# Two-layer transformer trunk with linear and stick-breaking attention and routed experts

A Trainium2 kernel in raw Bass, and a series of changes to it. Each change is traced through the code, then its result is given.

SP streams weight blocks into raw slots. For each block ACT's `split` writes a rounded high part, DVE's `split` writes the remainder, and PE multiplies with three matmuls per product, so `raw_loaded`, `hi_done`, `lo_done` and `blk_used` count the blocks through the four engines. Layer 0 runs gated linear attention and layer 1 runs stick-breaking attention on 16 heads, staged in pairs by Pool. After each, a router picks experts, Pool gathers token rows, the expert blocks run in hardware loops with overflow tiles behind them, and DVE adds the weighted results to `h`. Every engine has its own program, and only semaphore counts order one engine against another.

## The inputs

The reference program's inputs, by name, type and shape:

~~~text
x: float32 [1, 512, 1024]
a_norm: float32 [1, 1024]
a_w_in: float32 [1, 1024, 3088]
a_w_gk2: float32 [1, 16, 512]
a_b_gk2: float32 [1, 512]
a_o_norm: float32 [1, 256]
a_w_out: float32 [1, 1024, 1024]
kv_norm: float32 [1024]
w_kv: float32 [1024, 2048]
b_norm: float32 [1, 1024]
b_w_q: float32 [1, 1024, 1024]
b_w_out: float32 [1, 1024, 1024]
m_norm: float32 [2, 1024]
m_w_group: float32 [2, 1024, 4]
m_b_group: float32 [2, 4]
m_w_expert: float32 [2, 1024, 16]
m_b_expert: float32 [2, 16]
m_w_gate: float32 [2, 16, 1024, 512]
m_w_up: float32 [2, 16, 1024, 512]
m_w_down: float32 [2, 16, 512, 1024]
final_norm: float32 [1024]
~~~

## The kernel

This version passes the check below. Parts that the changes do not touch are left out, as marked.

~~~python
from contextlib import ExitStack
import concourse.bass as bass
import numpy as np
from concourse import mybir
F32 = mybir.dt.float32
F32R = mybir.dt.float32r
BF16 = mybir.dt.bfloat16
I32 = mybir.dt.int32
U32 = mybir.dt.uint32
ALU = mybir.AluOpType
ACT = mybir.ActivationFunctionType
AX = mybir.AxisListType
P = 128
D = 1024
T = 512
NT = T // P
KT = D // P
EPS = 1e-6
LAYERS = 2
GH, DK, DV, RANK, CHUNK = 4, 128, 256, 16, 64
GATE_NORM = 16.0
QK = GH * DK
GK0 = 2 * QK + D
G0 = GK0 + RANK
NCH = T // CHUNK
SH, SD = 16, 64
ZW = [T - P * i for i in range(NT)]
ZO = [0, T, 2 * T, 2 * T - P]
ZC = 2 * T + 2 * P
ZPARTS = [slice(T, ZC), slice(0, T)]
ZBLOCKS = [(1, 3, 2), (0,)]
NG, EG = 4, 4
NE = NG * EG
F = 512
NR = NG + NE
CAP = 96
MAX_OVER = 10
TILES = NE + MAX_OVER
ROWS = TILES * CAP
STEPS_OVER = (T - 1) // CAP
BK = 4
BN = 512
BW = BK * BN
RAW, RAW_E = 4, 6
SPLIT, SPLIT_E = 2, 4
A_BLOCKS = 16
E_BLOCKS = 6
L_BLOCKS = A_BLOCKS + NE * E_BLOCKS
SMALL = 9
class Chain:
    def __init__(self, eng, sem):
        self.eng, self.sem, self.n = eng, sem, 0
    def __call__(self, *instructions):
        for ins in instructions:
            ins.then_inc(self.sem, 1)
        self.n = self.n + len(instructions)
        self.eng.wait_ge(self.sem, self.n)
def trunk(nc, x, a_norm, a_w_in, a_w_gk2, a_b_gk2, a_o_norm, a_w_out, kv_norm, w_kv, b_norm, b_w_q,
          b_w_out, m_norm, m_w_group, m_b_group, m_w_expert, m_b_expert, m_w_gate, m_w_up, m_w_down,
          final_norm, out):
    with ExitStack() as ctx:
        def sb(name, shape, dt=F32):
            return ctx.enter_context(nc.sbuf_tensor(name, shape, dt))
        def sem(name):
            return ctx.enter_context(nc.semaphore(name))
        rows = nc.dram_tensor("normed_rows", [T, D], F32).ap()
        table = nc.dram_tensor("output_table", [ROWS, D], F32).ap()
# ... lines 68 to 103 left out
        over = sb("over", [1, MAX_OVER + 1], I32)
        def region(start, width):
            return pad[:, start:start + width]
        raw_slots = [raw[:, s, :] for s in range(RAW)] + [
# ... lines 108 to 120 left out
        onorm = region(14336, DV)
        sg = region(0, 4096).rearrange("p (i n) -> p i n", i=NT)
        cum = xn[:, 0:2, :].rearrange("p a (b t) -> p (a b) t", b=2)
        kT1 = region(0, 4096).rearrange("p (q t) -> p q t", q=KT)
        qT1 = region(4096, 4096).rearrange("p (q t) -> p q t", q=KT)
        kst = region(12288, 2 * T).rearrange("p (b t) -> p b t", b=2)
        qst = region(12288 + 2 * T, 2 * T).rearrange("p (b t) -> p b t", b=2)
        xnf = xn[:, :, :].rearrange("p i n -> p (i n)")
        vst = xnf[:, 2 * ZC:2 * ZC + 2 * T].rearrange("p (b i e) -> p b i e", b=2, i=NT)
        zt = [xnf[:, 0:ZC], xnf[:, ZC:2 * ZC]]
        wt = [raw[:, 0, 0:ZC], raw[:, 1, 0:ZC]]
        xg = pad[0:CAP, 0:2 * D].rearrange("p (b n) -> p b n", b=2)
        sil = pad[0:CAP, 2048:2048 + F]
# ... lines 134 to 165 left out
        over_cmp, over_f = scratch(MAX_OVER, NE), scratch(MAX_OVER + 1)
        logitsT = pad[0:NR, 9216:9216 + T]
        desc4 = sb("desc4", [P, NG])
        desc16 = sb("desc16", [P, NE])
        caps = sb("caps", [P, STEPS_OVER])
        index = sb("index", [P, CAP])
        token_id = sb("token_id", [P, NT])
        one16 = sb("one16", [P, NE])
        sel_b = sb("sel_b", [P, NT, NE], BF16)
        ps = ctx.enter_context(nc.psum_tensor("ps", [P, 8, 512], F32))
        psf = ps[:, :, :].rearrange("p b n -> p (b n)")
        def sems(names):
            return {n: sem(n) for n in names.split()}
# ... lines 179 to 181 left out
        A = sems("small_loaded hi_done act_chain ssq_done rs_first xT_hi_done panel_out lr_hi_done "
                 "gate_ln gate_exp ktok_out o_out r_hi_done group_exp second_exp z_exp z_ln L_hi_done "
                 "weights_done oT_hi_done logits_out router_loaded rows_stored")
        V = sems("lo_done dve_chain gains_out ms_ready diag_ready xn_ready xT_lo_done h_added lr_lo_done lr_out gates_in "
                 "gate_abs gate_cum q_dec k_inv gate_toend k_toend att_out state_done og_ready r_lo_done "
                 "group_diff second_diff sel_ready places_ready tokens_ready pos_ready combined z_abs L_done L_lo_done oT_lo_done")
        M = sems("gains_tr blk_used xT_tr lr_done gates_done ktok_tr att_done upd_done inter_done logits_done logits_tr "
                 "ranks_done lists_done z_done sums_done av_done")
        G = sems("consts pool_chain masked sg_ready staged gain_loaded zeroed over_ended")
# ... lines 191 to 194 left out
        E = expert_sems("first")
        O = [expert_sems(f"over{l}") for l in range(LAYERS)]
        OW = [{n: sem(f"over{l}_w_{n}") for n in "loaded hi lo used".split()}
# ... lines 198 to 200 left out
        def number(c, g=0):
            return 12 * g + c
        def expert_part(c):
            return c % L_BLOCKS - A_BLOCKS, c // L_BLOCKS
        def raw_slot(c):
            e = expert_part(c)[0]
            return e % RAW_E if e >= 0 else (e + A_BLOCKS) % RAW
# ... lines 208 to 221 left out
        def panel(w, col, k0):
            return w[k0 * P:(k0 + BK) * P, col:col + BN].rearrange("(k p) n -> p k n", p=P)
# ... lines 224 to 230 left out
        def expert_block(layer, kind, e, half):
            w = {"g": m_w_gate, "u": m_w_up, "d": m_w_down}[kind][layer]
            w = w[bass.ds(e, 1), :, :].rearrange("o k n -> (o k) n")
            if kind == "d":
                return w[:, half * BN:(half + 1) * BN].rearrange("(k p) n -> p k n", p=P)
            return w[half * BK * P:(half + 1) * BK * P, :].rearrange("(k p) n -> p k n", p=P)
        def blocks_of(layer):
            return layer * L_BLOCKS + A_BLOCKS
        PAIRS = (NE - 2) // 2
        LAST = 4 + E_BLOCKS * (NE - 2)
        def panel_banks(p):
            return slice(4 * (p % 2), 4 * (p % 2) + 4)
        def z_of(r):
            return psf[:, 1536 * r:1536 * r + ZC]
# ... lines 245 to 263 left out
        def _(sp):
            def load(src, c, g=0):
                if raw_before(c) >= 0:
                    sp.wait_ge(V["lo_done"], number(raw_before(c) + 1, g))
                sp.dma_start(raw_slots[raw_slot(c)].rearrange("p (k n) -> p k n", k=BK),
                             src).then_inc(raw_loaded[raw_slot(c)], 16)
            for i in range(NT):
                sp.dma_start(h[:, i, :], x[0, i * P:(i + 1) * P, :]).then_inc(x_loaded[i], 16)
            sp.wait_ge(A["small_loaded"], 16 * SMALL)
            for layer in range(LAYERS):
                for n, src in enumerate(streams[layer]):
                    load(src, layer * L_BLOCKS + n)
                B = blocks_of(layer)
                for n, (kind, half) in enumerate((k, f) for k in "gu" for f in (0, 1)):
                    if layer and n == 0:
                        sp.wait_ge(M["av_done"], SH)
                    load(expert_block(layer, kind, 0, half), B + n)
                sp.wait_ge(A["rows_stored"], 16 * NT * (layer + 1))
                for half in (0, 1):
                    load(expert_block(layer, "g", 1, half), B + 4 + half)
                sp.wait_ge(E["x_loaded0"], 16 * (8 * layer + 1))
                def step(e, c, g=0, last=False):
                    for n, (kind, d) in enumerate((("u", 0), ("d", -1), ("d", 0) if last else ("g", 1))):
                        for half in (0, 1):
                            load(expert_block(layer, kind, e + d, half), c + 2 * n + half, g)
                with sp.Fori(0, PAIRS) as g:
                    for k in range(2):
                        step(2 * g + (k + 1), B + 6 + E_BLOCKS * k, g)
                step(NE - 1, B + LAST + 2, last=True)
            for i in range(NT):
                sp.wait_ge(V["xn_ready"], NT * 2 + i + 1)
                sp.dma_start(out[0, i * P:(i + 1) * P, :], xn[:, i, :]).then_inc(out_stored, 16)
            sp.wait_ge(out_stored, 16 * NT)
        @block.scalar
        def _(act):
            def split(c, g=0):
                act.wait_ge(raw_loaded[raw_slot(c)], raw_loads(c, g))
                if split_before(c) >= 0:
                    act.wait_ge(M["blk_used"], number(split_before(c) + 1, g))
                se.copy(hi_slots[split_slot(c)], raw_slots[raw_slot(c)]).then_inc(A["hi_done"], 1)
            loads = [(lr_raw[:, :, :], a_w_in[0, :, GK0:GK0 + RANK].rearrange("(k p) r -> p k r", p=P))]
            loads += [(gain_rows[KT * n:KT * (n + 1), :], g.rearrange("(k p) -> k p", p=P))
# ... lines 306 to 327 left out
            def norm_squares(event):
                for i in range(NT):
                    wait_h(act, event, i)
                    if event == 0 and i == NT - 1:
                        act.wait_ge(V["gains_out"], 1)
                    se.activation(psf[:, D * i:D * (i + 1)], h[:, i, :], ACT.Square,
                                  accum_out=ss[:, i:i + 1]).then_inc(A["ssq_done"], 1)
                rsqrt_first(NT)
            def transposed_hi(turn, gain_no=None):
                for k in range(KT):
                    act.wait_ge(M["xT_tr"], KT * turn + k + 1)
                    if gain_no is None:
                        se.copy(xT_hi[:, k, :], ps[:, k % 4, :]).then_inc(A["xT_hi_done"], 1)
                    else:
                        n = KT * gain_no + k
                        se.activation(xT_hi[:, k, :], ps[:, k % 4, :], ACT.Copy,
                                      scale=gainT[:, n:n + 1]).then_inc(A["xT_hi_done"], 1)
            def panel_out(p, last_block, dst, func=ACT.Copy, scale=1.0):
                act.wait_ge(M["blk_used"], last_block + 1)
                se.activation(dst, ps[:, panel_banks(p), :], func, scale=scale).then_inc(A["panel_out"], 1)
            LN_EXP = "natural_log_exp_and_others"
            se.preload_act_table_set(LN_EXP)
            norm_squares(0)
            act.wait_ge(A["small_loaded"], 16 * SMALL)
            se.copy(lr_hi, lr_raw[:, :, :]).then_inc(A["lr_hi_done"], 1)
            split(0)
            split(1)
            transposed_hi(0, 0)
            load_small(router_loads, A["router_loaded"])
            act.wait_ge(V["gate_abs"], 1)
            se.activation(cum, cum, ACT.Exp, scale=-1.0).then_inc(A["gate_ln"], 1)
# ... lines 359 to 377 left out
            act.wait_ge(M["ktok_tr"], 1)
            se.copy(gate, ps[:, 0:4, :]).then_inc(A["ktok_out"], 1)
            for i in range(NT):
                act.wait_ge(M["inter_done"], 2 * i + 1)
                se.copy(xn[:, i, :], psf[:, 2048 + 1024 * (i % 2):3072 + 1024 * (i % 2)]).then_inc(A["o_out"], 1)
            rsqrt_first(NT * GH)
            for p in (4, 5):
                split(2 * p + 2)
                panel_out(p, 2 * p + 1, sg[:, :, (p - 4) * BN:(p - 3) * BN], ACT.Silu)
                split(2 * p + 3)
            transposed_hi(1)
            for n in range(A_BLOCKS - 2, A_BLOCKS + 1):
                split(n)
            def x_hi(S, i):
                for f in (0, 1):
                    act.wait_ge(S["x_tr"], 2 * i + (f + 1))
                    se.copy(xg_hi[:, 4 * f:4 * f + 4, :],
                            ps[:, 4 + f, 0:4 * CAP].rearrange("p (k c) -> p k c", k=4)).then_inc(S["x_hi"], 1)
# ... lines 396 to 399 left out
            def h_hi(S, i):
                act.wait_ge(S["h_tr"], i + 1)
                se.copy(ht_hi, ps[:, 6, 0:BK * CAP].rearrange("p (k c) -> p k c", k=BK)).then_inc(S["h_hi"], 1)
            def y_out(S, i, reuse=True):
                if reuse:
                    act.wait_ge(S["y_stored"], 16 * i)
                se.copy(y_sb, psf[0:CAP, 1024:2048]).then_inc(S["y_out"], 1)
            def experts(layer):
                B, I = blocks_of(layer), NE * layer
                split(B + 2)
                split(B + 3)
                x_hi(E, I)
                split(B + 4)
                split(B + 5)
                silu(E, I, layer > 0)
                split(B + 6)
                split(B + 7)
                x_hi(E, I + 1)
                h_hi(E, I)
                def step(i, c, g, more):
                    split(c + 4, g)
                    split(c + 5, g)
                    silu(E, i)
                    split(c + 6, g)
                    split(c + 7, g)
                    if more:
                        x_hi(E, i + 1)
                        split(c + 8, g)
                        split(c + 9, g)
                    else:
                        act.wait_ge(M["blk_used"], number(c + 6, g))
                    y_out(E, i - 1, not (isinstance(i, int) and i == 1))
                    h_hi(E, i)
                for k in range(2):
                    step(I + 1 + k, B + 4 + E_BLOCKS * k, 0, True)
                with act.Fori(1, PAIRS) as g:
                    for k in range(2):
                        step(2 * g + (I + 1 + k), B + 4 + E_BLOCKS * k, g, True)
                step(I + NE - 1, B + LAST, 0, False)
                act.wait_ge(M["blk_used"], B + NE * E_BLOCKS)
                y_out(E, I + NE - 1)
                S, W = O[layer], OW[layer]
                def tile(j):
                    act.wait_ge(S["turn"], j + 1)
                    e = act.value_load(over[0:1, bass.ds(j, 1)], min_val=0, max_val=NE - 1)
                    x_hi(S, j)
                    for b, (kind, half) in enumerate((k, f) for k in "gud" for f in (0, 1)):
                        if b:
                            act.wait_ge(W["lo"], 6 * j + b)
                        act.dma_start(over_raw.rearrange("p (k n) -> p k n", k=BK),
                                      expert_block(layer, kind, e, half)).then_inc(W["loaded"], 16)
                        act.wait_ge(W["loaded"], 96 * j + 16 * (b + 1))
                        if b >= SPLIT:
                            act.wait_ge(W["used"], 6 * j + (b - SPLIT + 1))
                        se.copy(w_hi[:, b % SPLIT, :], over_raw).then_inc(W["hi"], 1)
                        if b == 3:
                            silu(S, j, False)
                            h_hi(S, j)
                    act.wait_ge(W["used"], 6 * j + 6)
                    y_out(S, j, False)
                over_loop(act, layer, tile)
            def router_weights(layer):
                act.wait_ge(A["router_loaded"], 16 * len(router_loads))
                se.copy(r_hi[:, :, :], r_raw[:, layer, :, :]).then_inc(A["r_hi_done"], 1)
            def router(layer):
                act.wait_ge(M["logits_done"], layer + 1)
                se.copy(logitsT, ps[0:NR, 7, :]).then_inc(A["logits_out"], 1)
                for i in range(NT):
                    act.wait_ge(V["xn_ready"], NT * layer + i + 1)
                    act.dma_start(rows[i * P:(i + 1) * P, :], xn[:, i, :]).then_inc(A["rows_stored"], 16)
                act.wait_ge(V["group_diff"], layer + 1)
                se.activation(gd, gd, ACT.Exp).then_inc(A["group_exp"], 1)
                act.wait_ge(V["second_diff"], layer + 1)
                se.activation(ex, dd, ACT.Exp).then_inc(A["second_exp"], 1)
            se.preload_act_table_set(LN_EXP)
            router_weights(0)
            norm_squares(1)
            split(A_BLOCKS + 1)
            transposed_hi(2, 1)
            router(0)
            experts(0)
            B = L_BLOCKS
            split(B)
            se.preload_act_table_set(LN_EXP)
            norm_squares(2)
            split(B + 1)
            transposed_hi(3, 2)
            for q, dst in enumerate((kT1[:, 0:4, :], kT1[:, 4:8, :], v[:, :, 0:BN], v[:, :, BN:2 * BN])):
                split(B + 2 * q + 2)
                panel_out(8 + q, B + 2 * q + 1, dst)
                split(B + 2 * q + 3)
            transposed_hi(4, 3)
# ... lines 492 to 501 left out
            def L_hi(hd, r):
                for p, cols in enumerate(ZPARTS):
                    act.wait_ge(V["L_done"], 2 * hd + (p + 1))
                    se.copy(s_hi[:, cols], zt[r][:, cols]).then_inc(A["L_hi_done"], 1)
            def weights(hd, r, reuse=True):
                if reuse:
# ... lines 508 to 511 left out
            def oT_hi(q, b):
                act.wait_ge(M["av_done"], 2 * q + 2)
                se.copy(xT_hi[:, bass.ds(q, 1), :].rearrange("p o t -> p (o t)"), ps[:, 6 + b, :]).then_inc(A["oT_hi_done"], 1)
            softplus(0, 0)
            L_hi(0, 0)
            softplus(1, 1)
            def head(hd, r, pair, reuse=True, more=2):
                weights(hd, r % 2, reuse)
                if more > 0:
                    L_hi(hd + 1, (r + 1) % 2)
                if more > 1:
                    softplus(hd + 2, r % 2)
                if r % 2:
                    oT_hi(pair, r // 2)
            for hd in range(4):
                head(hd, hd, hd // 2, hd >= 2)
            with act.Fori(1, 3) as g:
                for r in range(4):
                    head(4 * g + r, r, 2 * g + r // 2)
            for hd in range(12, 16):
                head(hd, hd - 12, hd // 2, more=15 - hd)
            for n in range(A_BLOCKS - 2, A_BLOCKS + 1):
                split(B + n)
            router_weights(1)
            norm_squares(3)
            split(B + A_BLOCKS + 1)
            transposed_hi(5, 4)
            router(1)
            experts(1)
            se.preload_act_table_set(LN_EXP)
            norm_squares(4)
        @block.vector
        def _(dve):
            link = Chain(dve, V["dve_chain"])
            def split(c, g=0):
                dve.wait_ge(A["hi_done"], number(c + 1, g))
                ve.tensor_tensor(lo_slots[split_slot(c)], raw_slots[raw_slot(c)], hi_slots[split_slot(c)],
                                 ALU.subtract).then_inc(V["lo_done"], 1)
            norms = [0]
            def refine(width):
# ... lines 552 to 558 left out
            def norm_scale(event):
                dve.wait_ge(A["ssq_done"], NT * (event + 1))
                ve.tensor_scalar(ms[:, 0:NT], ss[:, 0:NT], 1.0 / D, EPS, ALU.mult, ALU.add).then_inc(V["ms_ready"], 1)
                refine(NT)
            def diagonals():
                for i in range(NT):
                    ve.tensor_scalar(diag[:, i, :], ident[:, :], rstd[:, i:i + 1], None, ALU.mult).then_inc(V["diag_ready"], 1)
# ... lines 566 to 570 left out
            def transposed_lo(turn, gain_no=None):
                for k in range(KT):
                    dve.wait_ge(A["xT_hi_done"], KT * turn + k + 1)
                    if gain_no is None:
                        ve.tensor_tensor(xT_lo[:, k, :], ps[:, k % 4, :], xT_hi[:, k, :],
                                         ALU.subtract).then_inc(V["xT_lo_done"], 1)
                    else:
                        n = KT * gain_no + k
                        ve.scalar_tensor_tensor(xT_lo[:, k, :], ps[:, k % 4, :], gainT[:, n:n + 1], xT_hi[:, k, :],
                                                ALU.mult, ALU.subtract).then_inc(V["xT_lo_done"], 1)
            def add_panel(p, last_block, half):
                dve.wait_ge(M["blk_used"], last_block + 1)
                for i in range(NT):
                    d = h[:, i, half * BN:(half + 1) * BN]
                    ins = ve.tensor_tensor(d, d, ps[:, 4 * (p % 2) + i, :], ALU.add)
                    if half:
                        ins.then_inc(V["h_added"], 1)
            dve.wait_ge(M["gains_tr"], 1)
            ve.tensor_copy(gainT[:, :], ps[:, 7, 0:5 * KT]).then_inc(V["gains_out"], 1)
            norm_scale(0)
            diagonals()
            dve.wait_ge(A["lr_hi_done"], 1)
            ve.tensor_tensor(lr_lo, lr_raw[:, :, :], lr_hi, ALU.subtract).then_inc(V["lr_lo_done"], 1)
            split(0)
            transposed_lo(0, 0)
            dve.wait_ge(M["lr_done"], 1)
            ve.tensor_copy(lrT, ps[0:RANK, 7, :]).then_inc(V["lr_out"], 1)
            split(1)
            dve.wait_ge(M["gates_done"], 1)
# ... lines 600 to 614 left out
            ve.tensor_tensor(gate_c, cum_c[:, :, CHUNK - 1:CHUNK].broadcast_to([P, GH * NCH, CHUNK]), cum_c,
                             ALU.subtract).then_inc(V["gate_toend"], 1)
            split(3)
            split(4)
# ... lines 619 to 657 left out
            transposed_lo(1)
            split(14)
            add_panel(6, 13, 0)
            split(15)
            split(16)
            add_panel(7, 15, 1)
            def x_lo(S, i):
                for f in (0, 1):
                    dve.wait_ge(S["x_hi"], 2 * i + (f + 1))
                    ve.tensor_tensor(xg_lo[:, 4 * f:4 * f + 4, :],
                                     ps[:, 4 + f, 0:4 * CAP].rearrange("p (k c) -> p k c", k=4),
                                     xg_hi[:, 4 * f:4 * f + 4, :], ALU.subtract).then_inc(S["x_lo"], 1)
            def mul(S, i, reuse=True):
                dve.wait_ge(S["silu"], i + 1)
# ... lines 672 to 674 left out
            def h_lo(S, i):
                dve.wait_ge(S["h_hi"], i + 1)
                ve.tensor_tensor(ht_lo, ps[:, 6, 0:BK * CAP].rearrange("p (k c) -> p k c", k=BK), ht_hi,
                                 ALU.subtract).then_inc(S["h_lo"], 1)
            def experts(layer):
                B, I = blocks_of(layer), NE * layer
                split(B + 2)
                split(B + 3)
                x_lo(E, I)
                for n in range(4, 8):
                    split(B + n)
                dve.wait_ge(M["blk_used"], B + 4)
                mul(E, I, layer > 0)
                x_lo(E, I + 1)
                h_lo(E, I)
                def step(i, c, g, more):
                    for n in range(4, 8):
                        split(c + n, g)
                    mul(E, i)
                    if more:
                        x_lo(E, i + 1)
                        split(c + 8, g)
                        split(c + 9, g)
                    h_lo(E, i)
                with dve.Fori(0, PAIRS) as g:
                    for k in range(2):
                        step(2 * g + (I + 1 + k), B + 4 + E_BLOCKS * k, g, True)
                step(I + NE - 1, B + LAST, 0, False)
                S, W = O[layer], OW[layer]
                def tile(j):
                    dve.wait_ge(S["turn"], j + 1)
                    x_lo(S, j)
                    for b in range(6):
                        dve.wait_ge(W["hi"], 6 * j + (b + 1))
                        ve.tensor_tensor(w_lo[:, b % SPLIT, :], over_raw, w_hi[:, b % SPLIT, :],
                                         ALU.subtract).then_inc(W["lo"], 1)
                        if b == 3:
                            dve.wait_ge(W["used"], 6 * j + 4)
                            mul(S, j, False)
                            h_lo(S, j)
                over_loop(dve, layer, tile)
            def over4(a, n):
                return a.unsqueeze(2).broadcast_to([P, NT, n])
            def per_expert(a):
                return a.unsqueeze(1).broadcast_to([P, NT, NE])
            def router_weights(layer):
                dve.wait_ge(A["r_hi_done"], layer + 1)
                ve.tensor_tensor(r_lo[:, :, :], r_raw[:, layer, :, :], r_hi[:, :, :], ALU.subtract).then_inc(V["r_lo_done"], 1)
            def router(layer):
# ... lines 724 to 784 left out
                for k in range(2):
                    half = slice(NT * k, NT * (k + 1))
                    tt(at_tile_t[:, half, :], at_tile[:, half, :],
                       token_id[:, :].unsqueeze(2).broadcast_to([P, NT, TILES]), ALU.mult).then_inc(V["places_ready"], 1)
                link(stt(p_k, tile_k, float(CAP), row_k, ALU.mult, ALU.add),
                     tt(over_cmp, ovend.unsqueeze(1).broadcast_to([P, MAX_OVER, NE]),
# ... lines 791 to 812 left out
                            dve.wait_ge(V["combined"], 2 * NT * layer + n)
                        ve.scalar_tensor_tensor(h[:, i, :], y_rows[n], w12[:, k, i:i + 1], h[:, i, :],
                                                ALU.mult, ALU.add).then_inc(V["combined"], 1)
            router_weights(0)
            norm_scale(1)
            diagonals()
            split(17)
            transposed_lo(2, 1)
            router(0)
            experts(0)
            B = L_BLOCKS
            split(B)
            combine(0)
# ... lines 826 to 834 left out
            def log_om(hd, r):
                for p, cols in enumerate(ZPARTS):
                    dve.wait_ge(M["z_done"], 2 * hd + (p + 1))
                    ve.tensor_scalar(zt[r][:, cols].bitcast(I32), z_of(r)[:, cols].bitcast(I32), 0x7FFFFFFF, None,
                                     ALU.bitwise_and).then_inc(V["z_abs"], 1)
# ... lines 840 to 843 left out
            def L_lo(hd, r):
                for p, cols in enumerate(ZPARTS):
                    dve.wait_ge(A["L_hi_done"], 2 * hd + (p + 1))
                    ve.tensor_tensor(s_lo[:, cols], zt[r][:, cols], s_hi[:, cols], ALU.subtract).then_inc(V["L_lo_done"], 1)
            def oT_lo(q, b):
                dve.wait_ge(A["oT_hi_done"], q + 1)
                hi, lo = (t[:, bass.ds(q, 1), :].rearrange("p o t -> p (o t)") for t in (xT_hi, xT_lo))
                ve.tensor_tensor(lo, ps[:, 6 + b, :], hi, ALU.subtract).then_inc(V["oT_lo_done"], 1)
            log_om(0, 0)
            L_lo(0, 0)
            log_om(1, 1)
            def head(hd, r, pair, more=2):
                if more > 0:
                    L_lo(hd + 1, (r + 1) % 2)
                if more > 1:
                    log_om(hd + 2, r % 2)
                if r % 2:
                    oT_lo(pair, r // 2)
# ... lines 862 to 867 left out
                head(hd, hd - 12, hd // 2, 15 - hd)
            split(B + 14)
            add_panel(14, B + 13, 0)
            split(B + 15)
            split(B + 16)
            add_panel(15, B + 15, 1)
            router_weights(1)
            norm_scale(3)
            diagonals()
            split(B + 17)
            transposed_lo(5, 4)
            router(1)
            experts(1)
            combine(1)
            norm_scale(4)
            normed(2)
        @block.tensor
        def _(pe):
            def three(o, a_hi, a_lo, b_hi, b_lo, start, stop):
                te.matmul(o, a_hi, b_hi, start=start, stop=False)
                te.matmul(o, a_hi, b_lo, start=False, stop=False)
                return te.matmul(o, a_lo, b_hi, start=False, stop=stop)
# ... lines 890 to 919 left out
                                ops = w_hi[:, s, cols], w_lo[:, s, cols], xT_hi[:, k, :], xT_lo[:, k, :]
                            else:
                                ops = xT_hi[:, k, part], xT_lo[:, k, part], w_hi[:, s, wide], w_lo[:, s, wide]
                            ins = three(o, *ops, start=k == 0, stop=k == KT - 1)
                    ins.then_inc(M["blk_used"], 1)
            pe.wait_ge(G["consts"], 1)
            pe.wait_ge(A["small_loaded"], 16 * SMALL)
            te.transpose(ps[:, 7, 0:5 * KT], gain_rows, ident[0:5 * KT, 0:5 * KT]).then_inc(M["gains_tr"], 1)
            def gate_input(k):
                if k == 0:
                    pe.wait_ge(V["lr_lo_done"], 1)
                ins = three(ps[0:RANK, 7, :], lr_hi[:, k, :], lr_lo[:, k, :], xT_hi[:, k, :], xT_lo[:, k, :],
                            start=k == 0, stop=k == KT - 1)
                if k == KT - 1:
                    ins.then_inc(M["lr_done"], 1)
            transposed(0, 0, gate_input)
            pe.wait_ge(V["lr_out"], 1)
            for i in range(GH):
                ins = te.matmul(ps[:, 4 + i, :], wgk2[:, DK * i:DK * (i + 1)], lrT, start=True, stop=True)
            ins.then_inc(M["gates_done"], 1)
            dense(0, 0, True)
            pe.wait_ge(V["gates_in"], GH)
# ... lines 942 to 1028 left out
            def experts(layer):
                B, I = blocks_of(layer), NE * layer
# ... lines 1031 to 1061 left out
                S, W = O[layer], OW[layer]
# ... lines 1063 to 1083 left out
            def router(layer):
                pe.wait_ge(A["logits_out"], layer + 1)
                for i in range(NT):
                    ins = te.transpose(ps[:, 6, NR * i:NR * (i + 1)], logitsT[:, P * i:P * (i + 1)], ident[0:NR, 0:NR])
                ins.then_inc(M["logits_tr"], 1)
                pe.wait_ge(V["sel_ready"], layer + 1)
                for i in range(NT):
                    o = ps[:, 5, NE * i:NE * (i + 1)]
                    for j in range(i):
                        te.matmul(o, ones_b[:, :], sel_b[:, j, :], start=j == 0, stop=False)
                    te.matmul(o, before[:, :], sel_b[:, i, :], start=i == 0, stop=True)
                o = ps[:, 5, NE * NT:NE * (NT + 1)]
                for j in range(NT):
                    ins = te.matmul(o, ones_b[:, :], sel_b[:, j, :], start=j == 0, stop=j == NT - 1)
                ins.then_inc(M["ranks_done"], 1)
                pe.wait_ge(V["places_ready"], 2 * layer + 2)
                for n in range(2 * NT):
                    ins = te.matmul(ps[0:CAP, 4, 0:TILES], at_row[:, n, :], at_tile_t[:, n, :], start=n == 0,
                                    stop=n == 2 * NT - 1)
                ins.then_inc(M["lists_done"], 1)
# ... lines 1104 to 1107 left out
            B = L_BLOCKS
# ... lines 1109 to 1115 left out
            pe.wait_ge(A["panel_out"], 9)
            transposed(4, 2)
            dense(12, B + 8, True)
            pe.wait_ge(A["panel_out"], 10)
            dense(13, B + 10, True)
            def scores(hd, r, b, pair, reuse=True):
                pe.wait_ge(G["staged"], 3 * pair + 2)
                rows = slice(SD * r, SD * (r + 1))
                for p, blocks in enumerate(ZBLOCKS):
                    if reuse:
                        pe.wait_ge(A["weights_done"], 2 * hd + (p - 3))
                    for i in blocks:
                        z = z_of(r)[:, ZO[i]:ZO[i] + ZW[i]]
                        te.matmul(z, kst[rows, b, P * i:P * (i + 1)], qst[rows, b, P * i:T], start=i != 3, stop=True,
                                  skip_group_check=True)
                    for i in blocks:
                        ins = te.matmul(z_of(r)[:, ZO[i]:ZO[i] + P], ident_b[:, :], neg_mask[:, :], start=False, stop=True,
                                        skip_group_check=True)
                    ins.then_inc(M["z_done"], 1)
            def sums(hd, r):
                for p, blocks in enumerate(ZBLOCKS):
# ... lines 1137 to 1140 left out
                            for part in (s_hi, s_lo):
                                ins = te.matmul(o, (neg_tri if i == j else neg_one)[:, :], part[:, ZO[j]:ZO[j] + ZW[j]],
                                                start=False, stop=True, skip_group_check=True)
                    ins.then_inc(M["sums_done"], 1)
            def values(hd, r, b, pair, reuse=True):
                pe.wait_ge(A["weights_done"], 2 * hd + 2)
                pe.wait_ge(G["staged"], 3 * pair + 3)
                if reuse:
                    pe.wait_ge(V["oT_lo_done"], pair - 1)
                rows = slice(SD * r, SD * (r + 1))
                for j in range(NT):
                    ins = te.matmul(ps[rows, 6 + b, P * j:T], vst[:, b, j, SD * r:SD * (r + 1)],
                                    wt[r][:, ZO[j]:ZO[j] + ZW[j]], start=j == 0, stop=j == NT - 1,
                                    skip_group_check=True)
                ins.then_inc(M["av_done"], 1)
            scores(0, 0, 0, 0, False)
            scores(1, 1, 0, 0, False)
            def head(hd, r, pair, reuse=True, more=True):
                sums(hd, r % 2)
                if more:
                    scores(hd + 2, r % 2, (r // 2 + 1) % 2, pair + 1)
                values(hd, r % 2, r // 2, pair, reuse)
# ... lines 1163 to 1177 left out
        def _(pool):
            link = Chain(pool, G["pool_chain"])
            gains = [m_norm[0], m_norm[1], final_norm]
            def load_gain(use):
                if use:
                    pool.wait_ge(V["xn_ready"], NT * use)
                pool.dma_start(gain[:, :], gains[use].partition_broadcast(P)).then_inc(G["gain_loaded"], 16)
            ge.memset(zeros[:, :], 0.0)
            def select(dst, src, op, fill, step, channel, base=0):
                return ge.affine_select(out=dst, in_=src, compare_op=op, fill=fill, base=base,
                                        pattern=[[step, dst.shape[-1]]], channel_multiplier=channel)
            for t, val in ((ident, 0.0), (ident_b, 0.0), (neg_mask, 0.0), (before, 1.0), (ones_b, 1.0), (one16, 1.0)):
                ge.memset(t[:, :], val)
            ge.memset(neg_tri[:, :].bitcast(F32), -1.0)
            ge.memset(neg_one[:, :].bitcast(F32), -1.0)
            link(ge.memset(reset, 1.0))
            select(ident[:, :], ident[:, :], ALU.not_equal, 1.0, -1, 1)
            select(ident_b[:, :], ident_b[:, :], ALU.not_equal, 1.0, -1, 1)
            select(neg_mask[:, :], neg_mask[:, :], ALU.is_gt, -1e30, 1, -1)
            select(before[:, :], before[:, :], ALU.is_gt, 0.0, 1, -1)
            select(neg_tri[:, :], neg_tri[:, :].bitcast(F32), ALU.is_ge, 0.0, -1, 1)
            ge.memset(reset.rearrange("p (c t) -> p c t", t=CHUNK)[:, :, 0:1], 0.0)
            for t, step, base, channel in ((desc4, -1, NG, 0), (desc16, -1, NE, 0), (caps, CAP, CAP, 0),
                                           (index, 1, 0, 0), (token_id, P, 0, 1)):
                last = ge.iota(t[:, :], pattern=[[step, t.shape[-1]]], base=base, channel_multiplier=channel,
                               allow_small_or_imprecise_dtypes=True)
            last.then_inc(G["consts"], 1)
            load_gain(0)
            pool.wait_ge(A["panel_out"], 1)
# ... lines 1207 to 1214 left out
            pool.wait_ge(G["masked"], 1)
            ge.memset(att3[0:CHUNK, :, CHUNK:P], 0.0).then_inc(G["masked"], 1)
            pool.wait_ge(A["panel_out"], 6)
            sg3 = sg.rearrange("p i (j e) -> p (i j) e", e=DV)
            ge.tensor_tensor(sg3, sg3, onorm.unsqueeze(1).broadcast_to([P, NT * GH, DV]), ALU.mult).then_inc(G["sg_ready"], 1)
            def experts(layer):
                I = NE * layer
                def gather(S, column, slot):
                    pool.indirect_dma_start(out=xg[:, slot, :], out_offset=None, in_=rows,
                                            in_offset=bass.IndirectOffsetOnAxis(ap=column, axis=0)).then_inc((S["x_loaded0"], S["x_loaded1"])[slot], 16)
                def column_copy(S, tile, slot):
                    ge.tensor_copy(token_now[:, slot:slot + 1], token[:, bass.ds(tile, 1)]).then_inc(S["column"], 1)
                pool.wait_ge(V["tokens_ready"], layer + 1)
                pool.wait_ge(A["rows_stored"], 16 * NT * (layer + 1))
                for slot in (0, 1):
                    gather(E, token[:, slot:slot + 1], slot)
                load_gain(layer + 1)
                def store(S, row):
                    pool.dma_start(table[bass.ds(row, CAP), :], y_sb).then_inc(S["y_stored"], 16)
                with pool.Fori(0, PAIRS) as g:
                    for k in range(2):
                        i = 2 * g + (1 + k)
                        pool.wait_ge(E["x_tr"], 2 * i + 2 * I)
                        column_copy(E, i + 1, k)
                        pool.wait_ge(E["column"], i + (NE - 2) * layer)
                        pool.sem_inc(E["column_seen"], 1)
                        gather(E, token_now[:, k:k + 1], k)
                        pool.wait_ge(E["y_out"], i + I)
                        store(E, (i - 1) * CAP)
                for i in (NE - 2, NE - 1):
                    pool.wait_ge(E["y_out"], I + i + 1)
                    store(E, i * CAP)
                pool.wait_ge(E["y_stored"], 16 * (I + NE))
                S = O[layer]
                def tile(j):
                    column_copy(S, j + NE, 0)
                    pool.wait_ge(S["column"], j + 1)
                    pool.sem_inc(S["column_seen"], 1)
                    gather(S, token_now[:, 0:1], 0)
                    pool.wait_ge(S["y_out"], j + 1)
                    pool.sem_inc(S["out_seen"], 1)
                    store(S, (j + NE) * CAP)
                    pool.wait_ge(S["y_stored"], 16 * j + 16)
                    pool.sem_inc(S["turn"], 1)
                pool.sem_inc(S["turn"], 1)
                over_loop(pool, layer, tile)
                pool.sem_inc(G["over_ended"], 1)
                for i in range(NT):
                    for k in range(2):
                        n = 2 * i + k
                        pool.indirect_dma_start(out=y_rows[n], out_offset=None, in_=table,
                                                in_offset=bass.IndirectOffsetOnAxis(ap=pos[:, k, i:i + 1], axis=0)).then_inc(gathered[n], 16)
            experts(0)
            pool.wait_ge(A["panel_out"], 12)
            def stage_qk(q, b):
                ge.tensor_copy(kst[:, b, :], kT1[:, bass.ds(q, 1), :].rearrange("p o t -> p (o t)")).then_inc(G["staged"], 1)
                ge.tensor_copy(qst[:, b, :], qT1[:, bass.ds(q, 1), :].rearrange("p o t -> p (o t)")).then_inc(G["staged"], 1)
            def stage_v(q, b):
                ge.tensor_copy(vst[:, b, :, :], v[:, :, bass.ds(q * P, P)]).then_inc(G["staged"], 1)
            for q in (0, 1):
                stage_qk(q, q)
                stage_v(q, q)
            with pool.Fori(1, 4) as g:
                for b in range(2):
                    pool.wait_ge(M["z_done"], 8 * g + (4 * b - 4))
                    stage_qk(2 * g + b, b)
                    pool.wait_ge(M["av_done"], 4 * g + (2 * b - 2))
                    stage_v(2 * g + b, b)
            experts(1)
_INS = ["x", "a_norm", "a_w_in", "a_w_gk2", "a_b_gk2", "a_o_norm", "a_w_out", "kv_norm", "w_kv", "b_norm",
        "b_w_q", "b_w_out", "m_norm", "m_w_group", "m_b_group", "m_w_expert", "m_b_expert", "m_w_gate",
        "m_w_up", "m_w_down", "final_norm"]
def kernel(**inputs):
    import numpy as np
    import concourse.bacc as bacc
# ... lines 1290 to 1292 left out
    for name in _INS:
        a = np.ascontiguousarray(inputs[name])
        arrays[f"in_{name}"] = a
        args.append(nc.dram_tensor(f"in_{name}", a.shape, mybir.dt.from_np(a.dtype), kind="ExternalInput").ap())
    args.append(nc.dram_tensor("out_h", [1, T, D], F32, kind="ExternalOutput").ap())
# ... lines 1298 to 1300 left out
~~~

## The check

Each version is built for the chip and then run in the instruction-level simulator with its race detector on. The run must end, and the outputs must be finite and agree with the reference within bounds. A version can fail by a data race (a PSUM bank conflict among them), a semaphore race, a deadlock, NaN or inf, wrong values, a read of memory that it has not written, or a refusal by the build. The simulator fills memory that was never written with NaN and refuses most reads of bytes that still belong to an earlier tile.

## Change 1, to the kernel above

~~~diff
--- before.py
+++ after.py
@@ -534,7 +534,6 @@
                 split(B + n)
             router_weights(1)
             norm_squares(3)
-            split(B + A_BLOCKS + 1)
             transposed_hi(5, 4)
             router(1)
             experts(1)
@@ -587,10 +586,10 @@
                         ins.then_inc(V["h_added"], 1)
             dve.wait_ge(M["gains_tr"], 1)
             ve.tensor_copy(gainT[:, :], ps[:, 7, 0:5 * KT]).then_inc(V["gains_out"], 1)
+            dve.wait_ge(A["lr_hi_done"], 1)
+            ve.tensor_tensor(lr_lo, lr_raw[:, :, :], lr_hi, ALU.subtract).then_inc(V["lr_lo_done"], 1)
             norm_scale(0)
             diagonals()
-            dve.wait_ge(A["lr_hi_done"], 1)
-            ve.tensor_tensor(lr_lo, lr_raw[:, :, :], lr_hi, ALU.subtract).then_inc(V["lr_lo_done"], 1)
             split(0)
             transposed_lo(0, 0)
             dve.wait_ge(M["lr_done"], 1)
~~~

The change removes ACT's split(B + A_BLOCKS + 1) after norm_squares(3) and moves DVE's lr_hi_done wait and lr_lo subtraction ahead of norm_scale(0). Two things are to be checked: whether ACT's hi_done increments still meet every count that DVE's split(B + 17) and later splits await, and whether ACT can reach the lr_hi copy without anything DVE produces from norm_scale(0) onward.

ACT's `split` adds one to `hi_done` per block, and DVE's `split(B + 17)`, with `B = L_BLOCKS` = 112, awaits `number(130)` = 130. ACT's loop before it ends with block 128, so with block 129's split gone the count there is 129. That is one short, but it lies in layer 1, and an earlier wait already never clears.

On DVE, right after the `gains_out` copy, now stands `dve.wait_ge(A["lr_hi_done"], 1)`. Behind it are `norm_scale(0)`, whose `tensor_scalar` writes `ms` and increments `ms_ready`, and `diagonals()`. The increment of `lr_hi_done` belongs to ACT's `se.copy(lr_hi, lr_raw[:, :, :])`, which follows `norm_squares(0)`. That call ends in `rsqrt_first(NT)`, the reciprocal root of the mean squares, which exist only once `norm_scale(0)` has written `ms`.

ACT passes `gains_out` and then needs `ms` with `ms_ready` at 0. DVE needs `lr_hi_done`, also at 0. Each count comes from an instruction behind the other's wait, so the kernel deadlocks before `split(0)`.

Verdict: it deadlocks.

Result: the version deadlocked.

~~~text
DeadlockException: Deadlock detected!
simulate(): machine quiescent with 64 timeline(s) still parked — deadlock:
  core 0 I-1771: parked on SemWait { wait: SyncWait { sync_type: semaphore, id: 118, ant_name: Some("lr_hi_done"), wait_mode: sem_ge_imm, wait_value: Some(1), wait_reg: None }, receive_overhead_ns: 7 }
  core 0 I-1773: parked on DeviceAcquire { device: Engine { engine: DVE, component: WAIT_STAGE }, role: OTHER, parts: DeviceParts { mask: 65535, mode: 0 } }
  core 0 I-1775: parked on DeviceAcquire { device: Engine { engine: DVE, component: WAIT_STAGE }, role: OTHER, parts: DeviceParts { mask: 65535, mode: 0 } }
  core 0 I-1777: parked on DeviceAcquire { device: Engine { engine: DVE, component: WAIT_STAGE }, role: OTHER, parts: DeviceParts { mask: 65535, mode: 0 } }
[cut]
~~~

## Change 2, to the kernel above

~~~diff
--- before.py
+++ after.py
@@ -124,7 +124,8 @@
         kT1 = region(0, 4096).rearrange("p (q t) -> p q t", q=KT)
         qT1 = region(4096, 4096).rearrange("p (q t) -> p q t", q=KT)
         kst = region(12288, 2 * T).rearrange("p (b t) -> p b t", b=2)
-        qst = region(12288 + 2 * T, 2 * T).rearrange("p (b t) -> p b t", b=2)
+        qst = [region(12288 + 2 * T, 2 * T).rearrange("p (b t) -> p b t", b=2),
+               gain[:, :].rearrange("p (b t) -> p b t", b=2)]
         xnf = xn[:, :, :].rearrange("p i n -> p (i n)")
         vst = xnf[:, 2 * ZC:2 * ZC + 2 * T].rearrange("p (b i e) -> p b i e", b=2, i=NT)
         zt = [xnf[:, 0:ZC], xnf[:, ZC:2 * ZC]]
@@ -169,6 +170,7 @@
         desc16 = sb("desc16", [P, NE])
         caps = sb("caps", [P, STEPS_OVER])
         index = sb("index", [P, CAP])
+        parity = sb("parity", [P, 2])
         token_id = sb("token_id", [P, NT])
         one16 = sb("one16", [P, NE])
         sel_b = sb("sel_b", [P, NT, NE], BF16)
@@ -1119,14 +1121,13 @@
             pe.wait_ge(A["panel_out"], 10)
             dense(13, B + 10, True)
             def scores(hd, r, b, pair, reuse=True):
-                pe.wait_ge(G["staged"], 3 * pair + 2)
-                rows = slice(SD * r, SD * (r + 1))
+                pe.wait_ge(G["staged"], 4 * pair + 3)
                 for p, blocks in enumerate(ZBLOCKS):
                     if reuse:
                         pe.wait_ge(A["weights_done"], 2 * hd + (p - 3))
                     for i in blocks:
                         z = z_of(r)[:, ZO[i]:ZO[i] + ZW[i]]
-                        te.matmul(z, kst[rows, b, P * i:P * (i + 1)], qst[rows, b, P * i:T], start=i != 3, stop=True,
+                        te.matmul(z, kst[:, b, P * i:P * (i + 1)], qst[r][:, b, P * i:T], start=i != 3, stop=True,
                                   skip_group_check=True)
                     for i in blocks:
                         ins = te.matmul(z_of(r)[:, ZO[i]:ZO[i] + P], ident_b[:, :], neg_mask[:, :], start=False, stop=True,
@@ -1144,7 +1145,7 @@
                     ins.then_inc(M["sums_done"], 1)
             def values(hd, r, b, pair, reuse=True):
                 pe.wait_ge(A["weights_done"], 2 * hd + 2)
-                pe.wait_ge(G["staged"], 3 * pair + 3)
+                pe.wait_ge(G["staged"], 4 * pair + 4)
                 if reuse:
                     pe.wait_ge(V["oT_lo_done"], pair - 1)
                 rows = slice(SD * r, SD * (r + 1))
@@ -1190,7 +1191,10 @@
                 ge.memset(t[:, :], val)
             ge.memset(neg_tri[:, :].bitcast(F32), -1.0)
             ge.memset(neg_one[:, :].bitcast(F32), -1.0)
+            ge.memset(parity[:, :], 0.0)
             link(ge.memset(reset, 1.0))
+            link(ge.memset(parity[0:SD, 0:1], 1.0))
+            link(ge.memset(parity[SD:P, 1:2], 1.0))
             select(ident[:, :], ident[:, :], ALU.not_equal, 1.0, -1, 1)
             select(ident_b[:, :], ident_b[:, :], ALU.not_equal, 1.0, -1, 1)
             select(neg_mask[:, :], neg_mask[:, :], ALU.is_gt, -1e30, 1, -1)
@@ -1228,7 +1232,8 @@
                 pool.wait_ge(A["rows_stored"], 16 * NT * (layer + 1))
                 for slot in (0, 1):
                     gather(E, token[:, slot:slot + 1], slot)
-                load_gain(layer + 1)
+                if layer:
+                    load_gain(2)
                 def store(S, row):
                     pool.dma_start(table[bass.ds(row, CAP), :], y_sb).then_inc(S["y_stored"], 16)
                 with pool.Fori(0, PAIRS) as g:
@@ -1266,9 +1271,13 @@
                                                 in_offset=bass.IndirectOffsetOnAxis(ap=pos[:, k, i:i + 1], axis=0)).then_inc(gathered[n], 16)
             experts(0)
             pool.wait_ge(A["panel_out"], 12)
+            ge.memset(qst[0][SD:P, :, :], 0.0)
+            link(ge.memset(qst[1][0:SD, :, :], 0.0))
             def stage_qk(q, b):
                 ge.tensor_copy(kst[:, b, :], kT1[:, bass.ds(q, 1), :].rearrange("p o t -> p (o t)")).then_inc(G["staged"], 1)
-                ge.tensor_copy(qst[:, b, :], qT1[:, bass.ds(q, 1), :].rearrange("p o t -> p (o t)")).then_inc(G["staged"], 1)
+                for r in range(2):
+                    ge.tensor_tensor(qst[r][:, b, :], qT1[:, bass.ds(q, 1), :].rearrange("p o t -> p (o t)"),
+                                     parity[:, r:r + 1].broadcast_to([P, T]), ALU.mult).then_inc(G["staged"], 1)
             def stage_v(q, b):
                 ge.tensor_copy(vst[:, b, :, :], v[:, :, bass.ds(q * P, P)]).then_inc(G["staged"], 1)
             for q in (0, 1):
@@ -1280,6 +1289,8 @@
                     stage_qk(2 * g + b, b)
                     pool.wait_ge(M["av_done"], 4 * g + (2 * b - 2))
                     stage_v(2 * g + b, b)
+            pool.wait_ge(M["z_done"], 2 * SH)
+            load_gain(1)
             experts(1)
 _INS = ["x", "a_norm", "a_w_in", "a_w_gk2", "a_b_gk2", "a_o_norm", "a_w_out", "kv_norm", "w_kv", "b_norm",
         "b_w_q", "b_w_out", "m_norm", "m_w_group", "m_b_group", "m_w_expert", "m_b_expert", "m_w_gate",
~~~

The change replaces qst with two parity-masked copies, the second in gain, makes scores contract over all 128 partitions, and loads the second gain after attention. Two things are to be checked: whether every use of gain as norm weights or as qst[1] ends before the next write to it, and whether the new staged thresholds in scores and values match four increments per pair.

`load_gain` overwrites `gain` only after `pool.wait_ge(V["xn_ready"], NT * use)`, so `xn_ready` at 4 frees the first weights. Pool's `experts(0)` waits for `rows_stored` at 64, and ACT issues those four stores behind `xn_ready` 1 to 4. The writes to `qst[1]` come later in Pool's program. `scores` adds two to `z_done` per head, so `2 * SH` = 32 covers all 16 heads; the Trainium skill's TensorE page states that matmuls complete in program order. `load_gain(1)` follows that wait, and `load_gain(2)` waits for `xn_ready` at 8. Each use of `gain` ends before the next write.

`stage_qk` increments `staged` three times and `stage_v` once. Pair p is ready at 4p + 3 and 4p + 4, exactly what `scores` and `values` await. Pair p = 2g + b reuses buffer b after `z_done` reaches 8g + 4b - 4 = 4(p - 1), which is all pairs through p - 2. `parity` is zero on the other head's 64 rows, so contracting over 128 partitions adds only zeros.

Verdict: it passes the check.

Result: the version passed the check.

## Change 3, on top of change 2

~~~diff
--- before.py
+++ after.py
@@ -349,9 +349,9 @@
                 se.activation(dst, ps[:, panel_banks(p), :], func, scale=scale).then_inc(A["panel_out"], 1)
             LN_EXP = "natural_log_exp_and_others"
             se.preload_act_table_set(LN_EXP)
+            act.wait_ge(A["small_loaded"], 16 * len(loads))
+            se.copy(lr_hi, lr_raw[:, :, :]).then_inc(A["lr_hi_done"], 1)
             norm_squares(0)
-            act.wait_ge(A["small_loaded"], 16 * SMALL)
-            se.copy(lr_hi, lr_raw[:, :, :]).then_inc(A["lr_hi_done"], 1)
             split(0)
             split(1)
             transposed_hi(0, 0)
@@ -388,7 +388,7 @@
                 panel_out(p, 2 * p + 1, sg[:, :, (p - 4) * BN:(p - 3) * BN], ACT.Silu)
                 split(2 * p + 3)
             transposed_hi(1)
-            for n in range(A_BLOCKS - 2, A_BLOCKS + 1):
+            for n in range(A_BLOCKS - 2, A_BLOCKS + 2):
                 split(n)
             def x_hi(S, i):
                 for f in (0, 1):
@@ -476,7 +476,6 @@
             se.preload_act_table_set(LN_EXP)
             router_weights(0)
             norm_squares(1)
-            split(A_BLOCKS + 1)
             transposed_hi(2, 1)
             router(0)
             experts(0)
@@ -1271,8 +1270,6 @@
                                                 in_offset=bass.IndirectOffsetOnAxis(ap=pos[:, k, i:i + 1], axis=0)).then_inc(gathered[n], 16)
             experts(0)
             pool.wait_ge(A["panel_out"], 12)
-            ge.memset(qst[0][SD:P, :, :], 0.0)
-            link(ge.memset(qst[1][0:SD, :, :], 0.0))
             def stage_qk(q, b):
                 ge.tensor_copy(kst[:, b, :], kT1[:, bass.ds(q, 1), :].rearrange("p o t -> p (o t)")).then_inc(G["staged"], 1)
                 for r in range(2):
~~~

The change moves ACT's lr_hi copy ahead of norm_squares(0), moves ACT's split of block 17 into the preceding split loop, and deletes the two qst memsets. Two things are to be checked: whether stage_qk writes every element of qst[0] and qst[1] before scores reads it, and whether the earlier split's raw_loaded and blk_used waits can be met with hi_done still in DVE's block order.

`stage_qk` runs `for r in range(2)` and writes `qst[r][:, b, :]`, 128 partitions by 512 columns, as `qT1` times `parity`. The parity column is 0.0 on the other head's 64 rows, so this product itself writes the zeros. `scores` waits for `staged` at 4 * pair + 3, which counts the `kst` copy and both products. Every element of buffer b is written before it is read.

Block 17 uses raw slot 1, last held by block 13. SP's load waits only on `lo_done` of an earlier block; even block 16's count, 17, comes from DVE's `split(16)`, ahead of `norm_scale(1)`. With `SPLIT` = 2, the block whose split slot 17 takes is 15 or earlier, so `blk_used` need be no more than 16. `add_panel(7, 15, 1)` awaits that 16 before writing the `h` that `norm_squares(1)` reads, so both waits are met without that call.

ACT splits 16 and then 17, so `hi_done` goes from 17 to DVE's 18. The `lr_hi` copy waits only on ACT's own loads.

Verdict: it passes the check.

Result: the version passed the check.

## Change 4, on top of change 3

~~~diff
--- before.py
+++ after.py
@@ -349,9 +349,9 @@
                 se.activation(dst, ps[:, panel_banks(p), :], func, scale=scale).then_inc(A["panel_out"], 1)
             LN_EXP = "natural_log_exp_and_others"
             se.preload_act_table_set(LN_EXP)
-            act.wait_ge(A["small_loaded"], 16 * len(loads))
+            norm_squares(0)
+            act.wait_ge(A["small_loaded"], 16 * SMALL)
             se.copy(lr_hi, lr_raw[:, :, :]).then_inc(A["lr_hi_done"], 1)
-            norm_squares(0)
             split(0)
             split(1)
             transposed_hi(0, 0)
@@ -388,7 +388,7 @@
                 panel_out(p, 2 * p + 1, sg[:, :, (p - 4) * BN:(p - 3) * BN], ACT.Silu)
                 split(2 * p + 3)
             transposed_hi(1)
-            for n in range(A_BLOCKS - 2, A_BLOCKS + 2):
+            for n in range(A_BLOCKS - 2, A_BLOCKS + 1):
                 split(n)
             def x_hi(S, i):
                 for f in (0, 1):
@@ -476,14 +476,15 @@
             se.preload_act_table_set(LN_EXP)
             router_weights(0)
             norm_squares(1)
+            split(A_BLOCKS + 1)
             transposed_hi(2, 1)
             router(0)
             experts(0)
             B = L_BLOCKS
             split(B)
+            split(B + 1)
             se.preload_act_table_set(LN_EXP)
             norm_squares(2)
-            split(B + 1)
             transposed_hi(3, 2)
             for q, dst in enumerate((kT1[:, 0:4, :], kT1[:, 4:8, :], v[:, :, 0:BN], v[:, :, BN:2 * BN])):
                 split(B + 2 * q + 2)
@@ -531,11 +532,10 @@
                     head(4 * g + r, r, 2 * g + r // 2)
             for hd in range(12, 16):
                 head(hd, hd - 12, hd // 2, more=15 - hd)
-            for n in range(A_BLOCKS - 2, A_BLOCKS + 1):
+            for n in range(A_BLOCKS - 2, A_BLOCKS + 2):
                 split(B + n)
             router_weights(1)
             norm_squares(3)
-            split(B + A_BLOCKS + 1)
             transposed_hi(5, 4)
             router(1)
             experts(1)
~~~

The change returns ACT's lr_hi copy and split(A_BLOCKS + 1) to later positions, and moves split(B + 1) before norm_squares(2) and split(B + A_BLOCKS + 1) before router_weights(1). Two things are to be checked: whether split(B + 1) can get its raw_loaded and blk_used counts without results of norm_squares(2), and whether hi_done still counts blocks in the order DVE's split expects in layer 1.

`split(B + 1)` with `B = L_BLOCKS` is block 113, in raw slot 1. Layer 0's last block there is 107, and DVE's `experts(0)` takes `lo_done` through block 111 before anything of `norm_scale(2)`. SP's `load` has no other wait. ACT leaves `experts(0)` past `act.wait_ge(M["blk_used"], B + NE * E_BLOCKS)`, 16 + 96 = 112, which covers every layer 0 block and so the one whose split slot block 113 takes; an overflow tile that wrote `w_hi` later ends behind ACT's own wait on `W["used"]`. Both counts stand without `norm_squares(2)`.

ACT's later loop now covers blocks 126 to 129, and `experts(1)` continues with 130. DVE's `split(B + 14)` to `split(B + 17)` await 127 to 130, so the ascending order holds. Block 129's load follows SP's wait on `av_done` at `SH` and on an earlier block's `lo_done`, which DVE's splits through `split(B + 16)` supply. Its split slot needs `blk_used` no higher than 128, and `add_panel(15, B + 15, 1)` awaits 128 before writing the `h` that `norm_squares(3)` reads.

In layer 0, DVE awaits `lr_hi_done` after `norm_scale(0)` and block 17 after `norm_scale(1)`, which matches ACT's restored order.

Verdict: it passes the check.

Result: the version passed the check.

## Change 5, to the kernel above

~~~diff
--- before.py
+++ after.py
@@ -923,15 +923,14 @@
                             ins = three(o, *ops, start=k == 0, stop=k == KT - 1)
                     ins.then_inc(M["blk_used"], 1)
             pe.wait_ge(G["consts"], 1)
-            pe.wait_ge(A["small_loaded"], 16 * SMALL)
+            pe.wait_ge(A["small_loaded"], 16 * 9)
             te.transpose(ps[:, 7, 0:5 * KT], gain_rows, ident[0:5 * KT, 0:5 * KT]).then_inc(M["gains_tr"], 1)
             def gate_input(k):
-                if k == 0:
-                    pe.wait_ge(V["lr_lo_done"], 1)
                 ins = three(ps[0:RANK, 7, :], lr_hi[:, k, :], lr_lo[:, k, :], xT_hi[:, k, :], xT_lo[:, k, :],
                             start=k == 0, stop=k == KT - 1)
                 if k == KT - 1:
                     ins.then_inc(M["lr_done"], 1)
+            pe.wait_ge(V["lr_lo_done"], 1)
             transposed(0, 0, gate_input)
             pe.wait_ge(V["lr_out"], 1)
             for i in range(GH):
~~~

The change moves PE's wait on lr_lo_done from the first gate_input call to before transposed(0, 0, gate_input), and writes the small_loaded count as 16 * 9. Two things are to be checked: whether ACT and DVE can reach the lr_lo_done increment without any transpose that transposed issues, and whether 16 * 9 is the full count that ACT's small loads add to small_loaded.

DVE's `lr_lo` subtraction stands ahead of `split(0)` and `transposed_lo(0, 0)`, and ACT's `lr_hi` copy stands ahead of `split(0)` and `transposed_hi(0, 0)`, where ACT waits on `xT_tr`. Before those points DVE waits on PE through `gains_tr`, and ACT's `norm_squares(0)` waits on the `gains_out` that follows it. The transpose that increments `gains_tr` is issued before the moved wait.

The norm work in between takes `ss` from squares of `h`, the loaded input, and `ms` from `ss`; no transposed data enters it. So `lr_lo_done` reaches 1 with nothing from `transposed` issued. The moved wait precedes every `gate_input` call in PE's program, so all eight calls read finished `lr_hi` and `lr_lo`.

`SMALL = 9`, and each DMA adds 16, so `16 * 9` is 144. That equals the `16 * SMALL` that PE's replaced line held and that SP and ACT still await on `small_loaded`. PE's read of `gain_rows` keeps the same guard at the same place.

Verdict: it passes the check.

Result: the version passed the check.
